# A change to a kernel

A Trainium2 kernel in Tile for eight cores. Each change is traced through the code before it is run; then its result is given, and at the end why.

## The inputs

From the reference program:

~~~python
D_MODEL = 2048
BATCH = 1
SEQ = 512
DEPTH = 1
HEAD_DIM = 128
MIX_W = D_MODEL
RET_HEADS = (MIX_W // 2) // HEAD_DIM
RET_W = RET_HEADS * HEAD_DIM
RET_CHUNK = 128
DSA_HEADS = (MIX_W // 2) // HEAD_DIM
DSA_KV_HEADS = 2
DSA_W = DSA_HEADS * HEAD_DIM
DSA_KV_W = DSA_KV_HEADS * HEAD_DIM
IDX_HEADS = 16
IDX_DIM = 64
TOPK_MAX = 256
Q_BLOCK = 128
D_FF = 4 * D_MODEL
N_MOD = 6
IN_SPLITS = (RET_W, RET_W, RET_W, RET_W,
             DSA_W, DSA_KV_W, DSA_KV_W,
             IDX_HEADS * IDX_DIM, IDX_DIM, IDX_HEADS)
IN_WIDTH = sum(IN_SPLITS)
EPS = 1e-6
kernel_name = "hybrid_retention_dsa_adaln_block"
_drawn_inputs = setup_float32
def setup_float32(seed: int = 0) -> dict:
    key = jax.random.key(0)
    ks = jax.random.split(key, 16)
    nrm = jax.random.normal
    f32 = jnp.float32
    return {
        "x": nrm(ks[0], (BATCH, SEQ, D_MODEL), f32),
        "c": nrm(ks[1], (BATCH, D_MODEL), f32),
        "w_ada": nrm(ks[2], (DEPTH, D_MODEL, N_MOD * D_MODEL), f32) * (0.5 * D_MODEL ** -0.5),
        "b_ada": nrm(ks[3], (DEPTH, N_MOD * D_MODEL), f32) * 0.01,
        "norm1_g": 1.0 + 0.02 * nrm(ks[4], (DEPTH, D_MODEL), f32),
        "norm2_g": 1.0 + 0.02 * nrm(ks[5], (DEPTH, D_MODEL), f32),
        "w_in": nrm(ks[6], (DEPTH, D_MODEL, IN_WIDTH), f32) * (D_MODEL ** -0.5),
        "ret_beta": 1.0 + 0.02 * nrm(ks[7], (DEPTH, RET_W), f32),
        "q_norm_g": 1.0 + 0.02 * nrm(ks[8], (DEPTH, HEAD_DIM), f32),
        "k_norm_g": 1.0 + 0.02 * nrm(ks[9], (DEPTH, HEAD_DIM), f32),
        "idx_k_norm_g": 1.0 + 0.02 * nrm(ks[10], (DEPTH, IDX_DIM), f32),
        "dsa_beta": 1.0 + 0.02 * nrm(ks[11], (DEPTH, DSA_W), f32),
        "w_out": nrm(ks[12], (DEPTH, MIX_W, D_MODEL), f32) * (MIX_W ** -0.5),
        "w_mlp1": nrm(ks[13], (DEPTH, D_MODEL, D_FF), f32) * (D_MODEL ** -0.5),
        "w_mlp2": nrm(ks[14], (DEPTH, D_FF, D_MODEL), f32) * (D_FF ** -0.5),
    }
def setup_float32(seed=0):
    import zlib
    import numpy as np
    out = dict(_drawn_inputs(seed))
    spreads = {}
    factors = {'b_ada': 3.281,
     'norm1_g': 8.0,
     'norm2_g': 21.226,
     'ret_beta': 36.558,
     'q_norm_g': 8.0,
     'k_norm_g': 8.0,
     'idx_k_norm_g': 8.0,
     'dsa_beta': 25.912}
    for name, (base, spread) in spreads.items():
        noise = np.random.default_rng([zlib.crc32(name.encode()), seed]).standard_normal(out[name].shape)
        drawn = base * np.exp(spread * noise) if base else spread * noise
        out[name] = __import__('jax').numpy.asarray(drawn.astype(out[name].dtype))
    for name, factor in factors.items():
        out[name] = (out[name] * factor).astype(out[name].dtype)
    return out
def setup_inputs():
    return {k: jnp.asarray(v).astype(jnp.bfloat16) for k, v in setup_float32(0).items()}
~~~

## The kernel

This version passes the check below. Parts that the changes do not touch are left out, as marked.

~~~python
import numpy as np
import ml_dtypes
from concourse import bass, mybir
BF = mybir.dt.bfloat16
F16 = mybir.dt.float16
F32 = mybir.dt.float32
OP = mybir.AluOpType
AF = mybir.ActivationFunctionType
AX = mybir.AxisListType
ENG = mybir.EngineType
EPS = 1e-6
NEG = -1e30
# ... lines 13 to 74 left out
def kernel(tc, ins, outs):
# ... lines 76 to 93 left out
    ):
        def T(shape, dt, name, pool_=per):
            return pool_.tile(shape, dt, name=name)
        def acc(name="acc"):
            return psa.tile([128, 512], F32, name=name, tag="acc")
# ... lines 99 to 102 left out
        def view(base, off, shape, dt):
            n = int(np.prod(shape[1:])) * (2 if dt == F32 else 1)
            ap = base[:, off : off + n]
            ap = ap if dt == BF else ap.bitcast(dt)
            if len(shape) == 3:
                ap = ap.rearrange("p (a b) -> p a b", a=shape[1])
            return ap
        arena = T([128, 32768], BF, "arena")
        U = [T([128, 4096], BF, f"U{h}") for h in range(2)]
        wout = T([128, 16, 256], BF, "wout")
        x = [arena[:, 2048 * q : 2048 * (q + 1)].rearrange("p (a d) -> p a d", a=4) for q in range(4)]
        xT = arena[:, 8192:16384].rearrange("p (k t) -> p k t", k=16)
        aAG = [arena[:, 16384 * h : 16384 * (h + 1)].rearrange("p (c r f) -> p c r f", c=4, r=8) for h in range(2)]
        slotAG = [arena[:, 16384 + 2048 * h : 18432 + 2048 * h].rearrange("p (r f) -> p r f", r=8) for h in range(2)]
        slot16 = [slotAG[h].bitcast(F16) for h in range(2)]
        yrAG = [arena[:, 24576 + 2048 * h : 26624 + 2048 * h].rearrange("p (r f) -> p r f", r=8) for h in range(2)]
        ydAG = [arena[:, 28672 + 2048 * h : 30720 + 2048 * h].rearrange("p (r f) -> p r f", r=8) for h in range(2)]
        uAG = [U[h][:].rearrange("p (r f) -> p r f", r=8) for h in range(2)]
        outAG = [[U[h][:, 2048 * t : 2048 * (t + 1)].rearrange("p (r f) -> p r f", r=8) for t in range(2)] for h in range(2)]
# ... lines 122 to 128 stand in the diff
        wi2 = [b2.tile([128, 16, 128], BF, name=f"wi2_{i}", offset=4096 * i) for i in range(4)]
        xg = b2.tile([128, 16, 512], BF, name="xg", offset=16384)
        order = tc.manual_schedule(engines={ENG.SP, ENG.PE, ENG.DVE, ENG.Activation, ENG.Pool})
# ... lines 132 to 138 stand in the diff
            def AG(out, in_, pat="R p f -> S p R f"):
                s = cc.sems[nsem[0]]
                nsem[0] += 1
                inc = cc.remote_dma_broadcast_einops(out, in_, remote_sem=s, repeat=pat)
                cc.wait_inc(s, inc, acquire=[out])
            def A2A(out, in_):
                s = cc.sems[nsem[0]]
                nsem[0] += 1
                inc = cc.remote_dma_broadcast_einops(out, in_, remote_sem=s, rearrange="R p S f -> S p R f")
                cc.wait_inc(s, inc, acquire=[out])
# ... lines 149 to 156 left out
            ta = T([128, 640], F16, "ta")
# ... lines 158 to 191 left out
            aselh = [ta[:, 256:384], ta[:, 384:512]]
            swapm = ta[:, 512:640]
            cos, sin = tcs[:, 0:512], tcs[:, 512:1024]
            idb = idt[:]
            rep = [tb[:, 128 * g : 128 * (g + 1)] for g in range(4)]
            sel16 = tb[:, 512:544]
            sgn, ff, f1, A1, A2, f6 = (pc[:, i : i + 1] for i in range(6))
            ones32 = T([128, 128], F32, "ones32")
# ... lines 200 to 211 left out
            id32 = T([128, 128], F32, "id32")
# ... lines 213 to 244 left out
            def ada(m, wt_):
                ps = mps("adaps")
                for j in range(2):
                    for k in range(16):
                        pe.matmul(ps[:, 2 * j : 2 * j + 2], wt_[:, k, 128 * j : 128 * (j + 1)], chl[:, k, :], start=k == 0, stop=k == 15)
                sb = rot.tile([128, 4], F32, name="adasb", tag="adasb")
                dve.tensor_copy(sb[:], ps[:, 0:4])
                for j in range(2):
                    r_ = dve.scalar_tensor_tensor(mods[:, m, j : j + 1], sb[:, 2 * j : 2 * j + 1], cols[:, 16 + 6 * j + m : 17 + 6 * j + m], sb[:, 2 * j + 1 : 2 * j + 2], op0=OP.add, op1=OP.add)
                return r_
# ... lines 255 to 276 left out
            gp = T([128, 16], F32, "gp")
            gpf = T([128, 16], F32, "gpf")
            psG, p_iq, p_sl, p_dq = acc("psG"), acc("p_iq"), acc("p_sl"), acc("p_dq")
            def xt(q):
                for kk in range(4):
                    k = 4 * q + kk
                    ps = scp("xtp", BF)
                    for a in range(4):
                        pe.transpose(ps[:, 128 * a : 128 * (a + 1)], x[q][:, a, 128 * kk : 128 * (kk + 1)], idb)
                    if kk % 2 == 0:
                        dve.tensor_copy(xT[:, k, :], ps[:])
                    else:
                        act.copy(xT[:, k, :], ps[:])
            def gram(q):
                for k in range(4 * q, 4 * q + 4):
                    for a in range(4):
                        xa = xT[:, k, 128 * a : 128 * (a + 1)]
                        pe.matmul(psG[:, 128 * a : 128 * (a + 1)], xa, xa, start=(k == 0 and a == 0), stop=(k == 15 and a == 3))
            wlo = [view(U[1], 2048 * c, [128, 16, 128], F16) for c in range(2)]
            wd = b1.tile([128, 16, 128], F16, name="wd", offset=28672)
            whs = {}
            def prep(q):
                for k in range(4 * q, 4 * q + 4):
                    w = wi1t[q]
                    wh = rot.tile([128, 2, 128], F16, name="wh", tag="wh", bufs=4)
                    whs[k] = wh
                    act.activation(wh[:], w[:, 0:2, k % 4, :], AF.Copy, scale=gp[:, k : k + 1])
                    for c in (1, 0):
                        dve.scalar_tensor_tensor(wlo[c][:, k, :], w[:, c, k % 4, :], (gp, gpf)[c][:, k : k + 1], wh[:, c, :], op0=OP.mult, op1=OP.subtract)
            def mm_sl(q):
                for k in range(4 * q, 4 * q + 4):
                    pe.matmul(p_sl[:], wlo[1][:, k, :], xT[:, k, :], start=k == 0, stop=k == 15)
            def mm_hi(q):
                for k in range(4 * q, 4 * q + 4):
                    pe.matmul(p_iq[:], whs[k][:, 0, :], xT[:, k, :], start=k == 0, stop=False)
# ... lines 312 to 375 stand in the diff
            dve.tensor_tensor(sh1[:, :, 1], sh1f, sh1[:, :, 0], op=OP.subtract)
            bias = T([128, 7], F32, "bias")
            def biases(lo, blocks):
# ... lines 379 to 383 left out
                sb = rot.tile([128, 8], F32, name="biassb", tag="biassb")
                dve.tensor_copy(sb[:, 0 : 2 * n], ps[:, 0 : 2 * n])
                sv = sb[:, 0 : 2 * n].rearrange("p (i two) -> p i two", two=2)
                dve.tensor_tensor(bias[:, lo : lo + n], sv[:, :, 0], sv[:, :, 1], op=OP.add)
            def w1col(c):
                return lambda k: wi1t[k // 4][:, c, k % 4, :]
# ... lines 390 to 397 stand in the diff
            def gen_qk():
                for i in range(2):
                    p_qk[i] = acc(f"p_qk{i}")
                    for k in range(16):
                        pe.matmul(p_qk[i][:], wi2[i][:, k, :], xg[:, k, :], start=k == 0, stop=False)
                        yield
            g_qk = gen_qk()
            def fill(g, n):
                for _ in range(n):
# ... lines 407 to 413 stand in the diff
                return rot.tile([128, 256], F32, name=name, tag=name, bufs=bufs)
            class H:
                pass
            P = [H(), H()]
            def half(h):
                return slice(256 * h, 256 * (h + 1))
            def slot1(h):
                o = P[h]
                o.vs = tmp("vs")
                dve.scalar_tensor_tensor(o.vs[:], rms_b[:, half(h)], bias[:, 1:2], p_sl[:, half(h)], op0=OP.mult, op1=OP.add)
                sq = tmp("sq")
                act.activation(sq[:], o.vs[:], AF.Square)
                pe.matmul(pss_[h][:, 0:256], onesA[:], sq[:], start=False, stop=True)
            def rs_of(ps):
                m2 = tmp("m2")
                act.activation(m2[:], ps[:, 0:256], AF.Ln)
                act.activation(m2[:], m2[:], AF.Exp, scale=-0.5)
                return m2
            def slot2(h):
                o = P[h]
                m2 = rs_of(pss_[h])
                sv = tmp("sv", 1)
# ... lines 436 to 446 stand in the diff
                act.activation(sq[:], p_dq[:, half(h)], AF.Square)
                o.psd = mps("msq_d")
                pe.matmul(o.psd[:, 0:256], idE[:], rms2[:, half(h)], start=True, stop=False)
                pe.matmul(o.psd[:, 0:256], onesD[:], sq[:], start=False, stop=True)
# ... lines 451 to 484 stand in the diff
            dve.tensor_copy(colC[:], colps[:, 0:14])
            dsab = colC[:, 0:8]
# ... lines 487 to 496 stand in the diff
            def throttled(d, n=2):
                if len(bulk) >= n:
                    after(d, bulk[-n])
                bulk.append(d)
            def load_ada2(m, t_):
                for kh in range(2):
                    throttled(sp(out=t_[:, 8 * kh : 8 * kh + 8, :], in_=wada[:, 8 * kh : 8 * kh + 8, bass.ds(pid * 256 + m * 2048, 256)]))
            d_ = load_wi2(2)
            after(d_, last)
            bulk.append(d_)
# ... lines 507 to 514 stand in the diff
            w1in = ins["w_mlp1"][0].rearrange("(k p) c -> p k c", p=128)
            w2in = ins["w_mlp2"][0].rearrange("(k p) c -> p k c", p=128)
            w1h = [b1.tile([128, 16, 512], BF, name=f"w1_{i}", offset=16384 * i) for i in range(2)]
# ... lines 518 to 524 stand in the diff
            vg = [view(U[1], 1024 + 512 * g, [128, 4, 128], F16) for g in range(2)]
            iqq = [view(U[1], 2048 + 512 * h, [128, 256], F32).rearrange("p (b r j) -> p b r j", b=2, r=8) for h in range(2)]
            qq = [view(U[1], 3072 + 256 * h, [128, 256], F16).rearrange("p (b r j) -> p b r j", b=2, r=8) for h in range(2)]
            orig = [view(arena, 20480 + 512 * h, [128, 256], F32) for h in range(2)]
            wk = [view(arena, 21504 + 512 * h, [128, 256], F32) for h in range(2)]
            L = [view(arena, 22528 + 256 * h, [128, 128], F32) for h in range(2)]
            Z = [view(arena, 23040 + 256 * h, [128, 128], F32) for h in range(2)]
            pool.memset(orig[1][:, 192:256], LOW)
            def ik1(h):
                o = P[h]
                o.psk = mps("psk")
                for i, r in enumerate((4, 5, 6)):
                    pe.matmul(o.psk[:, 0:256], selik, slot16[h][:, r, :], start=i == 0, stop=i == 2)
                o.sq = tmp("sq")
                act.activation(o.sq[:], o.psk[:, 0:256], AF.Square)
            def ik2(h):
                o = P[h]
                ps = mps("ikms")
                pe.matmul(ps[:, 0:256], blk, o.sq[:], start=True, stop=True)
                o.rs = tmp("m2")
                act.activation(o.rs[:], ps[:, 0:256], AF.Ln, bias=epsc[:])
                act.activation(o.rs[:], o.rs[:], AF.Exp, scale=-0.5)
            def ik3(h):
                dve.scalar_tensor_tensor(ik[:, half(h)], P[h].psk[:, 0:256], idxg, P[h].rs[:], op0=OP.mult, op1=OP.mult)
            def hw1(h):
# ... lines 550 to 561 stand in the diff
                h, bb, nk = b // 2, b % 2, 128 * (b + 1)
                r_ = []
                for e in range(2):
                    pr = slice(64 * e, 64 * e + 64)
                    psc = scp("psc")
                    pe.matmul(psc[:, 0:nk], iqq[h][pr, bb].rearrange("p r j -> p (r j)"), ik[pr, 0:nk], start=True, stop=True)
                    r = view(arena, 12288 + 2048 * (b % 2) + 1024 * e, [128, 512], F32)
                    act.activation(r[:, 0:nk], psc[:, 0:nk], AF.Relu)
                    r_.append(r)
                return r_
            def wsum(b, r_, pscore, g0):
                h, bb = b // 2, b % 2
                w = 64 * (b + 1)
                for hf in range(2):
                    po = pscore[32 * (g0 + hf) : 32 * (g0 + hf) + 32, 0:w]
                    for e in range(2):
                        pe.matmul(po, S32[h][:, 2 * e + bb, :], r_[e][:, w * hf : w * (hf + 1)], start=e == 0, stop=(e == 1 and hf == 0))
                    if hf == 1:
                        pe.matmul(po[:, w - 128 : w], sel16, cbt[:], start=False, stop=True)
            def gen_sort(h):
# ... lines 582 to 596 left out
            ydin = [T([128, 8, 2, 16], BF, f"ydin{h}") for h in range(2)]
            def vtrans(h):
                for g in range(2):
                    ps = mps("vtp", F16)
                    for c in range(2):
                        pe.transpose(ps[:, 128 * c : 128 * (c + 1)], slot16[h][:, 2 + g, 128 * c : 128 * (c + 1)], id16)
                    act.copy(vg[g][:, 2 * h : 2 * h + 2, :], ps[:, 0:256].rearrange("p (c d) -> p c d", c=2))
            def gen_dsa(b):
                h, bb, nk = b // 2, b % 2, 128 * (b + 1)
                psl = scp("psl")
                for g in range(2):
                    q = qq[h][:, bb, 4 * g : 4 * g + 4, :].rearrange("p r j -> p (r j)")
                    for hh in range(h + 1):
                        lo, hi = 256 * hh, min(nk, 256 * (hh + 1))
# ... lines 611 to 621 left out
                sm = rot.tile([128, 1], F32, name="sm", tag="sm")
                act.activation(p[:, 0:nk], psl[:, 0:nk], AF.Exp, bias=nmx[:], accum_out=sm[:])
                yield
                rs = rot.tile([128, 1], F32, name="rs", tag="rs")
                dve.reciprocal(rs[:], sm[:])
                dve.tensor_scalar(p[:, 0:nk], p[:, 0:nk], rs[:], None, op0=OP.mult)
                pst = mps("pst", F16)
                for c in range(b + 1):
                    pe.transpose(pst[:, 128 * c : 128 * (c + 1)], p[:, 128 * c : 128 * (c + 1)], id16)
                pT = rot.tile([128, 512], F16, name="pT", tag="pT")
                act.copy(pT[:, 0:nk], pst[:, 0:nk])
# ... lines 633 to 637 left out
                dve.tensor_tensor(ydin[h][:, :, bb, :], pso[:, 0:128].rearrange("p (h j) -> p h j", h=8), dsab.unsqueeze(2).to_broadcast([128, 8, 16]), op=OP.mult)
                yield
            rot_qk = [view(arena, 3072 + 512 * i, [128, 512], BF) for i in range(2)]
# ... lines 641 to 647 stand in the diff
                ps = mps("swp")
                pe.matmul(ps[:], swapm, rv16[i], start=True, stop=True)
                act.copy(swb[i], ps[:])
            def rotate3(i):
                dve.tensor_tensor(rv16[i], rv16[i], cos, op=OP.mult)
                dve.tensor_tensor(swb[i], swb[i], sin, op=OP.mult)
                dve.tensor_tensor(rot_qk[i], rv16[i], swb[i], op=OP.add)
            rv = view(arena, 4096, [128, 4, 128], F16)
# ... lines 656 to 665 stand in the diff
                    pvg[a] = acc(f"pvg{a}")
                    for k in range(16):
                        for i in range(2):
# ... lines 669 to 675 stand in the diff
            def gate(h):
                lo = 256 * h
                sgf = sg.rearrange("p a d -> p (a d)")[:, lo : lo + 256]
                e_ = sge[:, lo : lo + 256]
                dve.tensor_scalar(e_, sgf, -80.0, None, op0=OP.max)
                act.activation(e_, e_, AF.Exp, scale=-1.0)
                act.activation(e_, e_, AF.Ln, bias=1.0)
                act.activation(e_, e_, AF.Exp, scale=-1.0)
                dve.tensor_tensor(sgf, sgf, e_, op=OP.mult)
            sS = [view(arena, 6656 + (0, 512, 896, 1152)[i], [128, 512 - 128 * i], BF) for i in range(4)]
            def ret_scores(i):
                N = 512 - 128 * i
                ps = scp("psS")
                pe.matmul(ps[:, 0:N], rot_qk[1][:, 128 * i : 128 * (i + 1)], rot_qk[0][:, 128 * i : 512], start=True, stop=True)
                dve.scalar_tensor_tensor(sS[i], ps[:, 0:N], rstdc[:, i : i + 1], D[:, 0:N], op0=OP.mult, op1=OP.mult)
            yrin = [T([128, 256], BF, f"yrin{h}") for h in range(2)]
            def gen_ret(j):
# ... lines 693 to 695 left out
                st = rot.tile([128, 6], F32, name="st", tag="st")
                mv = rot.tile([128, 2], F32, name="mv", tag="mv")
                dve.bn_stats(st[:], pso[:, 0:128])
                dve.bn_aggr(mv[:], st[:])
                lr = rot.tile([128, 1], F32, name="lr", tag="lr")
                act.activation(lr[:], mv[:, 1:2], AF.Ln, bias=mse[:, j : j + 1])
                act.activation(lr[:], lr[:], AF.Exp, scale=-0.5)
                sgr = rot.tile([128, 128], F32, name="sgr", tag="sgr")
                act.activation(sgr[:], sg[:, j, :], AF.Copy, scale=lr[:])
                yield
                y = rot.tile([128, 128], BF, name="y", tag="y")
                dve.scalar_tensor_tensor(y[:], pso[:, 0:128], mv[:, 0:1], sgr[:], op0=OP.subtract, op1=OP.mult)
                pst = scp("pst_r", BF)
                pe.transpose(pst[:, 0:128], y[:], idb)
                act.activation(yrin[j // 2][:, 128 * (j % 2) : 128 * (j % 2 + 1)], pst[:, 0:128], AF.Copy, scale=retb)
                if j % 2 == 1:
# ... lines 712 to 817 stand in the diff
            w2c = [None] * 4
            for i in range(3):
                w2c[i] = b2.tile([128, 16, 256], BF, name=f"w2_{i}", offset=8192 * i)
                for kh in range(2):
                    throttled(sp(out=w2c[i][:, 8 * kh : 8 * kh + 8, :], in_=w2in[:, 16 * i + 8 * kh : 16 * i + 8 * kh + 8, :]))
            wg2 = b2.tile([128, 16, 256], BF, name="wg2", offset=24576)
# ... lines 824 to 829 left out
            def wout_a(h):
                pm[h] = acc("pm")
                for j in range(2):
                    for k in range(8):
                        pe.matmul(pm[h][:, 256 * j : 256 * (j + 1)], wout[:, k, 128 * j : 128 * (j + 1)], yrAG[h][:, k, :], start=(j == 0 and k == 0), stop=False)
            def wout_b(h):
                yd = ydAG[h].rearrange("p c (h b j) -> p h b c j", h=8, b=2)
                for j in range(2):
                    for k in range(8):
# ... lines 839 to 846 stand in the diff
                    dve.tensor_scalar(u[:, j, :], x1[:, j, hs], g2s[:, j : j + 1], None, op0=OP.mult)
                AG(uAG[h], u[:].rearrange("p j t -> p (j t)"))
                ps = mps("ssqp")
                for t in range(2):
                    for j in range(2):
                        pe.matmul(ps[:, t : t + 1], sq[:, j, 128 * t : 128 * (t + 1)], onesb[:], start=j == 0, stop=j == 1)
                si = T([128, 2], F32, f"ssqi{h}")
                dve.tensor_copy(si[:], ps[:, 0:2])
                AG(ssqAG[h][:], si[:])
            def norm_x1(h):
                m = T([128, 2], F32, f"m{h}")
                dve.tensor_reduce(m[:], ssqAG[h][:].rearrange("p r t -> p t r"), axis=AX.X, op=OP.add)
                dve.tensor_scalar(m[:], m[:], 1.0 / 2048, EPS, op0=OP.mult, op1=OP.add)
# ... lines 860 to 862 left out
                act.activation(ln[:], ln[:], AF.Exp, scale=0.5)
                ps = mps("rms2p")
                for t in range(2):
                    dve.tensor_scalar(dg[:, 2 * h + t, :], id32[:], ln[:, t : t + 1], None, op0=OP.mult)
                    pe.matmul(ps[:, 128 * t : 128 * (t + 1)], ones32[:], dg[:, 2 * h + t, :], start=True, stop=True)
                act.copy(rms2b[h][:], ps[:, 0:256])
            x1t = T([128, 4, 256], BF, "x1t")
            def x1_tok(h):
                for t in range(2 * h, 2 * h + 2):
                    ps = scp("x1tp", BF)
                    for j in range(2):
                        pe.transpose(ps[:, 128 * j : 128 * (j + 1)], x1[:, j, 128 * t : 128 * (t + 1)], idb)
                    act.copy(x1t[:, t, :], ps[:, 0:256])
            b2c = T([128, 8], F32, "b2c")
            def mlp1(h, f, ain):
# ... lines 878 to 884 stand in the diff
                for c in range(4):
                    ain = rot.tile([128, 2, 256], BF, name="ain", tag="ain", bufs=3)
                    for i in range(2):
# ... lines 888 to 890 left out
                    AG(aAG[h][:, c], ain[:].rearrange("p i t -> p (i t)"))
            g2b = T([128, 256], F32, "g2b")
            def mlp2(h, t):
                py = acc("py")
                for c in range(4):
# ... lines 896 to 902 stand in the diff
                AG(outAG[h][t], ob[:])
                r0 = 256 * h + 128 * t
                nc.sync.dma_start(out=outs[0][0, r0 : r0 + 128, :].rearrange("p (r f) -> p r f", r=8), in_=outAG[h][t])
# ... lines 906 to 912 stand in the diff
            x1_tok(0)
            norm_x1(0)
            fill(g_sB, 2)
# ... lines 916 to 922 left out
            d2, d3 = gen_dsa(2), gen_dsa(3)
            def hook(f):
                if f == 0:
                    fill(g_sB, 3)
                elif f == 1:
                    fill(g_sB, 4)
                elif f == 2:
                    fill(g_sB, 99)
# ... lines 931 to 935 left out
                    fill(d2, 1)
                    fill(d3, 1)
                elif f == 5:
# ... lines 939 to 944 stand in the diff
            w2c[3] = b2.tile([128, 16, 256], BF, name="w2_3", offset=24576)
            for kh in range(2):
                throttled(sp(out=w2c[3][:, 8 * kh : 8 * kh + 8, :], in_=w2in[:, 48 + 8 * kh : 56 + 8 * kh, :]))
            psg = mps("psg")
            for i in range(2):
                dve.tensor_scalar(dg[:, i, :], id32[:], mods[:, 5, i : i + 1], None, op0=OP.mult)
                pe.matmul(psg[:, 128 * i : 128 * (i + 1)], ones32[:], dg[:, i, :], start=True, stop=True)
            act.copy(g2b[:], psg[:, 0:256])
# ... lines 953 to 959 left out
~~~

## The check

Each version is built for the chip and then run in the instruction-level simulator with its race detector on. The run must end, and the outputs must be finite and agree with the reference within bounds. A version can fail by a data race, a semaphore race, a deadlock, NaN or inf, wrong values, a read of memory that it has not written, or a refusal by the build. The simulator fills memory that was never written with NaN and refuses most reads of bytes that still belong to an earlier tile. Tile gives a tile its slot at its first write; tiles of one tag take their slots in the order in which the code first writes them, while other ready work may be reordered; a deadlock over slots is found when the kernel is built. The race detector takes semaphore waits and drains, with what follows from them, as order. Queue order serves between TensorE's matmuls and transposes, except in the row-tile case below; on another engine it does not order a compute instruction's write after an earlier compute instruction's read, whatever the distance. It also counts as data races, when nothing orders them, two engines on one PSUM bank and 32-partition quadrant, reads included; two matmuls from different row tiles of one tiling mode into one bank and quadrant; and two Pool instructions in which different Q7 cores both read or both write the same 16 partitions, the cores being counted from each operand's start partition. A wait on an engine's compute instruction covers its earlier compute instructions. Most reads of SBUF or PSUM bytes last written under another tensor's name are refused, padding included.

## Change 1, to the kernel above

~~~diff
--- before.py
+++ after.py
@@ -122,7 +122,8 @@
         sc1AG = T([128, 8, 2], F32, "sc1AG")
         sh1AG = T([128, 8, 2], F32, "sh1AG")
         sh2AG = T([128, 8, 2], F32, "sh2AG")
-        a2aO = [T([128, 8, 64], F32, f"a2aO{h}") for h in range(2)]
+        a2aO = [T([128, 8, 48], F32, f"a2aO{h}") for h in range(2)]
+        a2aQ = T([128, 8, 32], F32, "a2aQ")
         ssqAG = [T([128, 8, 2], F32, f"ssqAG{h}") for h in range(2)]
         wi1t = [b1.tile([128, 3, 4, 128], BF, name=f"wi1_{q}", offset=3072 * q) for q in range(4)]
         wad = [b1.tile([128, 16, 256], BF, name=f"wad{i}", offset=12288 + 8192 * i) for i in range(2)]
@@ -132,7 +133,7 @@
         with order, tc.collective(
             replica_groups=[list(range(8))],
             shared_outs=[arena[:, 16384:], arena[:, 0:16384], U[0][:], U[1][:], sc1AG[:], sh1AG[:], sh2AG[:]]
-            + [t[:] for t in a2aO + ssqAG],
+            + [t[:] for t in a2aO + ssqAG + [a2aQ]],
             sems=32,
         ) as cc:
             nsem = [0]
@@ -312,64 +313,63 @@
             def mm_lo(q):
                 for k in range(4 * q, 4 * q + 4):
                     pe.matmul(p_iq[:], wlo[0][:, k, :], xT[:, k, :], start=False, stop=False)
-            def mk_wd(q, n=4):
-                for k in range(4 * q, 4 * q + n):
-                    act.activation(wd[:, k, :], wi1t[k // 4][:, 2, k % 4, :], AF.Copy, scale=gp[:, k : k + 1])
+            def mk_wd(q):
+                for k in range(4 * q, 4 * q + 4):
+                    dve.tensor_scalar(wd[:, k, :], wi1t[k // 4][:, 2, k % 4, :], gp[:, k : k + 1], None, op0=OP.mult)
             def mm_dq(q):
                 for k in range(4 * q, 4 * q + 4):
                     pe.matmul(p_dq[:], wd[:, k, :], xT[:, k, :], start=k == 0, stop=False)
             def make_xg(q):
                 for k in range(4 * q, 4 * q + 4):
                     dve.tensor_scalar(xg[:, k, :], xT[:, k, :], gp[:, k : k + 1], None, op0=OP.mult)
+            dg0 = view(arena, 4096, [128, 4, 128], F32)
             dg = T([128, 4, 128], F32, "dg")
             ms = T([128, 4], F32, "ms")
             rms_b, rms2 = (view(U[0], 1024 * i, [128, 512], F32) for i in range(2))
             xt(0)
             dve.scalar_tensor_tensor(gp[:], sc1AG[:].rearrange("p r j -> p (r j)"), 1.0, n1c, op0=OP.add, op1=OP.mult)
             dve.tensor_scalar(gpf[:], gp[:], ff, None, op0=OP.mult)
+            gram(0)
             prep(0)
-            gram(0)
+            xt(1)
             mm_sl(0)
             mm_hi(0)
-            xt(1)
-            mm_lo(0)
+            gram(1)
             make_xg(0)
             prep(1)
-            gram(1)
+            mm_lo(0)
             mm_sl(1)
             mm_hi(1)
-            mk_wd(0)
-            mm_dq(0)
-            mm_lo(1)
-            make_xg(1)
-            mk_wd(1)
             m0 = ada(0, wad[1])
             AG(sh1AG[:], mods[:, 0, :])
-            mm_dq(1)
+            make_xg(1)
             xt(2)
+            mm_lo(1)
+            gram(2)
             prep(2)
-            gram(2)
-            mm_sl(2)
-            mm_hi(2)
-            mm_lo(2)
-            make_xg(2)
             act.activation(onesA[:], ones32[:], AF.Copy, scale=A1)
             act.activation(idA2[:], id32[:], AF.Copy, scale=A2)
+            mm_sl(2)
             xt(3)
+            mm_hi(2)
             gram(3)
             rmsps = mps("rmsps")
             for h in range(2):
                 sl_ = slice(256 * h, 256 * (h + 1))
-                dgh = dg[:, 2 * h : 2 * h + 2, :]
-                dve.tensor_tensor(dgh, psG[:, sl_].rearrange("p (a d) -> p a d", a=2), id32[:].unsqueeze(1).to_broadcast([128, 2, 128]), op=OP.mult)
-                pe.matmul(rmsps[:, sl_], ones32[:], dgh.rearrange("p a d -> p (a d)"), start=True, stop=True)
+                dve.tensor_tensor(dg0[:, 2 * h : 2 * h + 2, :], psG[:, sl_].rearrange("p (a d) -> p a d", a=2), id32[:].unsqueeze(1).to_broadcast([128, 2, 128]), op=OP.mult)
+            prep(3)
+            mm_lo(2)
+            for h in range(2):
+                sl_ = slice(256 * h, 256 * (h + 1))
+                pe.matmul(rmsps[:, sl_], ones32[:], dg0[:, 2 * h : 2 * h + 2, :].rearrange("p a d -> p (a d)"), start=True, stop=True)
                 act.activation(rms_b[:, sl_], rmsps[:, sl_], AF.Ln, scale=1.0 / 2048, bias=epsc[:])
                 act.activation(rms_b[:, sl_], rms_b[:, sl_], AF.Exp, scale=0.5)
-            prep(3)
-            mm_sl(3)
             for h in range(2):
                 sl_ = slice(256 * h, 256 * (h + 1))
                 dve.tensor_scalar(rms2[:, sl_], rmsps[:, sl_], 1.0 / 2048, EPS, op0=OP.mult, op1=OP.add)
+            mm_sl(3)
+            rb16 = T([128, 512], BF, "rb16")
+            dgb = T([128, 5, 128], BF, "dgb")
             sh1 = T([128, 16, 2], BF, "sh1")
             sh1f = sh1AG[:].rearrange("p r j -> p (r j)")
             dve.tensor_copy(sh1[:, :, 0], sh1f)
@@ -390,8 +390,6 @@
             pss_ = [scp("msq_s0"), scp("msq_s1")]
             for h in range(2):
                 pe.matmul(pss_[h][:, 0:256], idA2[:], rms2[:, 256 * h : 256 * (h + 1)], start=True, stop=False)
-            dve.tensor_reduce(ms[:], dg[:], axis=AX.X, op=OP.add)
-            dve.tensor_scalar(ms[:], ms[:], 1.0 / 2048, EPS, op0=OP.mult, op1=OP.add)
             biases(1, [w1col(1)])
             dve.tensor_tensor(bias[:, 1:2], bias[:, 1:2], f1, op=OP.mult)
             p_qk = [None, None]
@@ -407,7 +405,8 @@
                     if next(g, "end") == "end":
                         return
             slot_in = [view(arena, 256 * h, [128, 256], F16) for h in range(2)]
-            a2aI = [view(U[0], 2048 + 1024 * h, [128, 8, 64], F32) for h in range(2)]
+            a2aI = [view(U[0], 2048 + 768 * h, [128, 8, 48], F32) for h in range(2)]
+            a2aQI = view(U[0], 3584, [128, 8, 32], F32)
             def own(ap):
                 return ap.rearrange("p (b s j) -> p b s j", b=2, s=8)
             def tmp(name, bufs=2):
@@ -436,11 +435,15 @@
                 dve.scalar_tensor_tensor(sv[:], o.vs[:], sgn, m2[:], op0=OP.mult, op1=OP.mult)
                 hi = rot.tile([128, 256], F16, name="hi", tag="hi", bufs=1)
                 dve.tensor_copy(hi[:], sv[:])
-                dve.scalar_tensor_tensor(slot_in[h], hi[:], f6, sv[:], op0=OP.mult, op1=OP.add)
+                r_ = dve.scalar_tensor_tensor(slot_in[h], hi[:], f6, sv[:], op0=OP.mult, op1=OP.add)
                 AG(slotAG[h], slot_in[h].bitcast(BF))
+                return r_
             def add_bias(pp, c, i):
                 dve.tensor_scalar(dg[:, i, :], id32[:], bias[:, c : c + 1], None, op0=OP.mult)
                 pe.matmul(pp[:], dg[:, i, :], rms_b, start=False, stop=True)
+            def add_bias16(pp, c, i):
+                dve.tensor_scalar(dgb[:, i, :], idb, bias[:, c : c + 1], None, op0=OP.mult)
+                pe.matmul(pp[:], dgb[:, i, :], rb16[:], start=False, stop=True)
             def dq1(h):
                 o = P[h]
                 sq = tmp("sq")
@@ -451,34 +454,33 @@
             def iq_out(h):
                 iv = a2aI[h][:, :, 0:32].rearrange("p s (b j) -> p b s j", b=2)
                 act.copy(iv, own(p_iq[:, half(h)]))
+                k16 = a2aI[h].bitcast(F16)
+                act.copy(k16[:, :, 64:96].rearrange("p s (b j) -> p b s j", b=2), own(slot_in[h]))
+                A2A(a2aO[h][:], a2aI[h])
             def q_out(h):
                 m2 = rs_of(P[h].psd)
-                k16 = a2aI[h].bitcast(F16)
-                act.copy(k16[:, :, 96:128].rearrange("p s (b j) -> p b s j", b=2), own(slot_in[h]))
-                qv = k16[:, :, 64:96].rearrange("p s (b j) -> p b s j", b=2)
+                k16 = a2aQI.bitcast(F16)
+                qv = k16[:, :, 32 * h : 32 * h + 32].rearrange("p s (b j) -> p b s j", b=2)
                 for b in range(2):
                     ts = slice(256 * h + 128 * b, 256 * h + 128 * (b + 1))
                     r_ = dve.scalar_tensor_tensor(
                         qv[:, b], p_dq[:, ts].rearrange("p (s j) -> p s j", s=8), gqk[:], own(m2[:])[:, b], op0=OP.mult, op1=OP.mult)
-                A2A(a2aO[h][:], a2aI[h])
                 return r_
+            mk_wd(0)
+            mk_wd(1)
             mm_hi(3)
             slot1(0)
+            slot1(1)
             mm_lo(3)
-            slot1(1)
+            slot2(0)
+            biases(0, [w1col(0)])
+            add_bias(p_iq, 0, 1)
+            last = slot2(1)
+            dve.tensor_copy(rb16[:], rms_b)
             mk_wd(2)
-            mm_dq(2)
-            slot2(0)
-            slot2(1)
             mk_wd(3)
-            mm_dq(3)
-            biases(2, [w1col(2)])
-            biases(0, [w1col(0)])
-            add_bias(p_dq, 2, 0)
-            dq1(0)
-            dq1(1)
-            add_bias(p_iq, 0, 1)
-            make_xg(3)
+            iq_out(0)
+            iq_out(1)
             colps = scp("colps2", BF)
             pe.transpose(colps[:, 0:14], rowsC[:], idb[0:14, 0:14])
             colC = T([128, 14], F32, "colC")
@@ -487,10 +489,9 @@
             retb, qg, kg, idxg = (colC[:, i : i + 1] for i in (8, 9, 10, 11))
             gqk = T([128, 1], F32, "gqk")
             dve.scalar_tensor_tensor(gqk[:], qg, 128 ** -0.5, kg, op0=OP.mult, op1=OP.mult)
-            iq_out(0)
-            q_out(0)
-            iq_out(1)
-            last = q_out(1)
+            make_xg(3)
+            mm_dq(0)
+            mm_dq(1)
             xo = T([128, 2, 512], BF, "xo")
             sp(out=xo[:], in_=xT[:, bass.ds(pid * 2, 2), :])
             bulk = []
@@ -507,8 +508,8 @@
             throttled(load_wi2(3))
             throttled(sp(out=tcs[:], in_=dcs[:, :]))
             throttled(sp(out=D[:], in_=dpd[bass.ds(pid, 1), :, :].rearrange("o p f -> p (o f)")))
-            wad2 = arena[:, 8192:12288].rearrange("p (k c) -> p k c", k=16)
-            load_ada2(2, wad2)
+            wad2 = [arena[:, 8192 + 4096 * i : 12288 + 4096 * i].rearrange("p (k c) -> p k c", k=16) for i in range(2)]
+            load_ada2(2, wad2[0])
             wo_in = ins["w_out"][0].rearrange("(k p) c -> p k c", p=128)
             for kh in range(2):
                 throttled(sp(out=wout[:, 8 * kh : 8 * kh + 8, :], in_=wo_in[:, 8 * kh : 8 * kh + 8, :]))
@@ -518,7 +519,6 @@
             def load_w1(i):
                 for kh in range(4):
                     throttled(sp(out=w1h[i][:, 4 * kh : 4 * kh + 4, :], in_=w1in[:, 4 * kh : 4 * kh + 4, 512 * i : 512 * (i + 1)]))
-            load_w1(0)
             def w1(k, f):
                 return w1h[f // 4][:, k, 128 * (f % 4) : 128 * (f % 4 + 1)]
             ik = view(U[1], 0, [128, 512], F32)
@@ -550,12 +550,15 @@
                 iv = a2aO[h][:, :, 0:32].rearrange("p r (b j) -> p b r j", b=2)
                 act.copy(iqq[h], iv)
                 a16 = a2aO[h][:].bitcast(F16)
-                act.copy(qq[h], a16[:, :, 64:96].rearrange("p r (b j) -> p b r j", b=2))
                 psw = scp("psw")
                 for e in range(2):
                     for i, r in enumerate((4, 5, 6)):
-                        pe.matmul(psw[:, 32 * e : 32 * e + 32], aselh[e], a16[:, r, 96:128], start=i == 0, stop=i == 2)
+                        pe.matmul(psw[:, 32 * e : 32 * e + 32], aselh[e], a16[:, r, 64:96], start=i == 0, stop=i == 2)
                 P[h].psw = psw
+            def qq_copy():
+                a16 = a2aQ[:].bitcast(F16)
+                for h in range(2):
+                    act.copy(qq[h], a16[:, :, 32 * h : 32 * h + 32].rearrange("p r (b j) -> p b r j", b=2))
             def hw2(h):
                 dve.tensor_tensor(S32[h][:, :, 0:16], P[h].psw[:, 0:64].rearrange("p (a j) -> p a j", a=4), mask16.unsqueeze(1).to_broadcast([128, 4, 16]), op=OP.mult)
             def scores(b, name):
@@ -641,7 +644,7 @@
             rv16 = [view(arena, 1024 + 512 * i, [128, 512], BF) for i in range(2)]
             def rotate1(i):
                 pp = p_qk[i]
-                add_bias(pp, 3 + i, 2 + i)
+                add_bias16(pp, 3 + i, 1 + i)
                 act.copy(rv16[i], pp[:])
             swb = [view(arena, 6656 + 512 * i, [128, 512], BF) for i in range(2)]
             def rotate2(i):
@@ -656,10 +659,9 @@
             sg = view(arena, 4608, [128, 4, 128], F32)
             sge = view(arena, 5632, [128, 512], F32)
             rstdc = T([128, 4], F32, "rstdc")
-            dgv = view(arena, 2048, [128, 256], F32)
             def bias_vg():
                 for i in range(2):
-                    dve.tensor_scalar(dgv[:, 128 * i : 128 * (i + 1)], id32[:], bias[:, 5 + i : 6 + i], None, op0=OP.mult)
+                    dve.tensor_scalar(dgb[:, 3 + i, :], idb, bias[:, 5 + i : 6 + i], None, op0=OP.mult)
             pvg = [None] * 4
             def gen_vg():
                 for a in range(4):
@@ -669,7 +671,7 @@
                             pe.matmul(pvg[a][:, 128 * i : 128 * (i + 1)], xg[:, k, 128 * a : 128 * (a + 1)], wi2[2 + i][:, k, :], start=(k == 0 and i == 0), stop=False)
                         if k % 2 == 1:
                             yield
-                    pe.matmul(pvg[a][:, 0:256], rms_b[:, 128 * a : 128 * (a + 1)], dgv, start=False, stop=True)
+                    pe.matmul(pvg[a][:, 0:256], rb16[:, 128 * a : 128 * (a + 1)], dgb[:, 3:5, :].rearrange("p a d -> p (a d)"), start=False, stop=True)
             def vg_out(a):
                 act.activation(rv[:, a, :], pvg[a][:, 0:128], AF.Copy, scale=rstdc[:, a : a + 1])
                 act.activation(sg[:, a, :], pvg[a][:, 128:256], AF.Copy, scale=rstdc[:, a : a + 1])
@@ -712,106 +714,105 @@
                     AG(yrAG[j // 2], yrin[j // 2][:])
                 yield
             mse = T([128, 4], F32, "mse")
+            ik1(0)
+            mm_dq(2)
+            ik2(0)
+            ik1(1)
+            hw1(0)
+            ik3(0)
+            hw2(0)
+            mm_dq(3)
+            ik2(1)
+            psA = acc("pscoreA")
+            r1 = scores(1, "a")
+            hw1(1)
+            ik3(1)
+            hw2(1)
+            wsum(1, r1, psA, 0)
+            act.copy(orig[0][0:64, 0:128], psA[0:64, 0:128])
+            g_sA = gen_sort(0)
+            biases(2, [w1col(2)])
+            load_w1(0)
+            fill(g_sA, 1)
+            add_bias16(p_dq, 2, 0)
+            fill(g_sA, 1)
+            r2 = scores(2, "b")
+            dq1(0)
+            dq1(1)
+            psB = acc("pscoreB")
+            wsum(2, r2, psB, 0)
+            act.copy(orig[1][0:64, 0:192], psB[0:64, 0:192])
+            r3 = scores(3, "c")
+            fill(g_sA, 3)
+            q_out(0)
+            q_out(1)
+            A2A(a2aQ[:], a2aQI)
+            dve.tensor_reduce(ms[:], dg0, axis=AX.X, op=OP.add)
+            dve.tensor_scalar(ms[:], ms[:], 1.0 / 2048, EPS, op0=OP.mult, op1=OP.add)
             dve.tensor_scalar(mse[:], ms[:], EPS, None, op0=OP.mult)
             act.activation(rstdc[:], ms[:], AF.Ln)
             act.activation(rstdc[:], rstdc[:], AF.Exp, scale=-0.5)
-            fill(g_qk, 10)
-            ik1(0)
-            fill(g_qk, 2)
-            ik2(0)
-            hw1(0)
-            ik3(0)
-            hw2(0)
-            fill(g_qk, 4)
-            psA = acc("pscoreA")
-            r1 = scores(1, "a")
-            fill(g_qk, 3)
-            ik1(1)
-            wsum(1, r1, psA, 0)
-            act.copy(orig[0][0:64, 0:128], psA[0:64, 0:128])
-            g_sA = gen_sort(0)
-            ik2(1)
-            hw1(1)
-            fill(g_sA, 1)
-            ik3(1)
-            hw2(1)
-            fill(g_sA, 1)
-            r2 = scores(2, "b")
+            fill(g_qk, 8)
+            wsum(3, r3, psB, 2)
+            act.copy(orig[1][64:128, :], psB[64:128, 0:256])
+            load_ada2(4, wad2[1])
+            fill(g_sA, 2)
+            fill(g_qk, 12)
+            vtrans(0)
+            qq_copy()
             fill(g_qk, 99)
             biases(3, [lambda k, i=i: wi2[i][:, k, :] for i in range(2)])
-            psB = acc("pscoreB")
-            wsum(2, r2, psB, 0)
-            act.copy(orig[1][0:64, 0:192], psB[0:64, 0:192])
-            fill(g_sA, 1)
+            fill(g_sA, 2)
             rotate1(0)
             rotate1(1)
+            d0 = gen_dsa(0)
+            fill(d0, 1)
+            biases(5, [lambda k, i=i: wi2[i][:, k, :] for i in (2, 3)])
+            bias_vg()
+            g_vg = gen_vg()
+            fill(g_vg, 4)
             fill(g_sA, 1)
-            r3 = scores(3, "c")
             rotate2(0)
-            vtrans(0)
-            wsum(3, r3, psB, 2)
-            act.copy(orig[1][64:128, :], psB[64:128, 0:256])
             rotate2(1)
-            d0 = gen_dsa(0)
-            fill(g_sA, 1)
-            fill(d0, 1)
-            g_vg = gen_vg()
-            biases(5, [lambda k, i=i: wi2[i][:, k, :] for i in (2, 3)])
-            fill(g_sA, 1)
-            bias_vg()
-            rotate3(0)
-            fill(g_sA, 1)
-            fill(g_vg, 4)
             fill(d0, 1)
             fill(g_vg, 5)
             vg_out(0)
             fill(g_sA, 1)
+            fill(d0, 1)
+            fill(g_sA, 2)
+            fill(g_vg, 6)
+            fill(g_sA, 99)
+            d1 = gen_dsa(1)
+            fill(d1, 1)
+            rotate3(0)
+            vtrans(1)
+            fill(g_vg, 3)
+            vg_out(1)
             rotate3(1)
-            fill(g_sA, 1)
-            fill(d0, 1)
+            fill(d1, 1)
+            gate(0)
             for i in range(2):
                 ret_scores(i)
-                fill(g_sA, 1)
+            fill(d1, 1)
+            AG(ydAG[0], ydin[0][:].rearrange("p h b j -> p (h b j)"))
+            rr = [gen_ret(j) for j in range(4)]
+            fill(rr[0], 1)
+            fill(rr[1], 1)
+            fill(g_vg, 6)
+            fill(rr[0], 1)
+            fill(rr[1], 1)
+            ada(2, wad2[0])
+            ada(4, wad2[1])
+            g_sB = gen_sort(1)
+            fill(g_sB, 1)
             fill(g_vg, 9)
-            vg_out(1)
-            gate(0)
-            fill(g_sA, 1)
-            rr = [gen_ret(j) for j in range(4)]
-            fill(g_vg, 4)
-            fill(g_sA, 1)
-            fill(rr[0], 1)
-            fill(g_sA, 1)
-            fill(rr[1], 1)
-            fill(g_vg, 5)
             vg_out(2)
-            fill(g_sA, 1)
-            fill(rr[0], 1)
-            fill(g_sA, 1)
-            fill(rr[1], 1)
-            fill(g_sA, 99)
+            fill(g_sB, 1)
             fill(g_vg, 99)
             vg_out(3)
-            d1 = gen_dsa(1)
-            fill(d1, 1)
-            vtrans(1)
-            for i in range(2, 4):
-                ret_scores(i)
-            gate(1)
-            fill(d1, 1)
-            fill(rr[2], 1)
-            fill(d1, 1)
-            AG(ydAG[0], ydin[0][:].rearrange("p h b j -> p (h b j)"))
-            fill(rr[3], 1)
-            fill(rr[2], 1)
-            fill(rr[3], 1)
-            ada(2, wad2)
-            g_sB = gen_sort(1)
-            wsc2 = b2.tile([128, 16, 256], BF, name="wsc2", offset=16384)
             wsh2 = b2.tile([128, 16, 256], BF, name="wsh2", offset=24576)
-            load_ada2(4, wsc2)
             load_ada2(3, wsh2)
             load_w1(1)
-            ada(4, wsc2)
             gate1 = mods[:, 2, :]
             g2s = T([128, 2], F32, "g2s")
             dve.scalar_tensor_tensor(g2s[:], mods[:, 4, :], 1.0, colC[:, 12:14], op0=OP.add, op1=OP.mult)
@@ -839,8 +840,8 @@
                         pe.matmul(pm[h][:, 256 * j : 256 * (j + 1)], wout[:, 8 + k, 128 * j : 128 * (j + 1)], yd[:, k], start=False, stop=(j == 1 and k == 7))
             def resid(h):
                 hs = half(h)
-                u = rot.tile([128, 2, 256], BF, name="u", tag="u", bufs=1)
-                sq = rot.tile([128, 2, 256], BF, name="sqx", tag="sqx", bufs=1)
+                u = rot.tile([128, 2, 256], BF, name="u", tag="vs")
+                sq = rot.tile([128, 2, 256], BF, name="sqx", tag="sq")
                 for j in range(2):
                     dve.scalar_tensor_tensor(x1[:, j, hs], pm[h][:, 256 * j : 256 * (j + 1)], gate1[:, j : j + 1], xo[:, j, hs], op0=OP.mult, op1=OP.add)
                     act.activation(sq[:, j, :], x1[:, j, hs], AF.Square)
@@ -878,7 +879,7 @@
                 pz = acc("pz")
                 for k in range(16):
                     pe.matmul(pz[:, 0:256], w1(k, f), uAG[h][:, k // 2, 256 * (k % 2) : 256 * (k % 2 + 1)], start=k == 0, stop=k == 15)
-                zz = rot.tile([128, 256], F32, name="zz", tag="zz")
+                zz = rot.tile([128, 256], F32, name="zz", tag="m2")
                 dve.scalar_tensor_tensor(zz[:], rms2b[h][:], b2c[:, f : f + 1], pz[:, 0:256], op0=OP.mult, op1=OP.add)
                 dve.scalar_tensor_tensor(ain[:, f % 2, :], zz[:], 0.0, zz[:], op0=OP.max, op1=OP.mult)
             def mlp1_half(h, hook=None):
@@ -896,7 +897,7 @@
                     for r in range(8):
                         for i in range(2):
                             pe.matmul(py[:, 0:256], aAG[h][:, c, r, 256 * i + 128 * t : 256 * i + 128 * (t + 1)], w2(8 * r + 2 * c + i), start=(c, r, i) == (0, 0, 0), stop=(c, r, i) == (3, 7, 1))
-                o1 = rot.tile([128, 256], F32, name="o1", tag="zz")
+                o1 = rot.tile([128, 256], F32, name="o1", tag="m2")
                 dve.scalar_tensor_tensor(o1[:], py[:, 0:256], rstd2[h][:, t : t + 1], g2b[:], op0=OP.mult, op1=OP.mult)
                 ob = rot.tile([128, 256], BF, name="ob", tag="ob")
                 dve.tensor_tensor(ob[:], o1[:], x1t[:, 2 * h + t, :], op=OP.add)
@@ -906,7 +907,13 @@
             wout_a(0)
             wout_b(0)
             resid(0)
-            wout_a(1)
+            for i in range(2, 4):
+                ret_scores(i)
+            gate(1)
+            fill(rr[2], 1)
+            fill(rr[3], 1)
+            fill(rr[2], 1)
+            fill(rr[3], 1)
             ada(3, wsh2)
             AG(sh2AG[:], mods[:, 3, :])
             load_ada2(5, wg2)
@@ -939,6 +946,7 @@
                     fill(d3, 1)
                     AG(ydAG[1], ydin[1][:].rearrange("p h b j -> p (h b j)"))
             mlp1_half(0, hook)
+            wout_a(1)
             wout_b(1)
             resid(1)
             ada(5, wg2)
~~~

### Trace

1. The hunks in diff order.
 - `a2aO` shrinks to `[128,8,48]`; new `a2aQ [128,8,32]`, added to `shared_outs`.
 - Front phase reordered: `mk_wd` moves from ACT to DVE, `dg0` is an F32 view at arena 4096, the calls of `xt/gram/prep/mm_*/make_xg/mk_wd` are rearranged, and `rb16` and `dgb` are new.
 - The `ms` reduction leaves its old place.
 - `a2aI`/`a2aQI` are re-laid in U[0].
 - `slot2` returns its last DVE instruction; `add_bias16` is new.
 - `iq_out` now sends the A2A with the slot halves; `q_out` fills `a2aQI`. The middle call list is rewritten.
 - `mm_dq(0..1)` precede the bulk loads.
 - `wad2` becomes two arena views; `load_w1(0)` moves later.
 - `hw1` indices change, `qq_copy` is new; `rotate1`, `bias_vg`, `gen_vg` use bf16 biases.
 - The main call list is rewritten; `wsc2` is gone.
 - `u`, `sqx`, `zz`, `o1` move to tags `vs`, `sq`, `m2`.
 - `ret_scores(2..3)`, `gate(1)`, `rr[2..3]` and `wout_a(1)` move later.

2. A2A shapes. `a2aI[h]` is 8·48 F32 = 768 BF elements: U[0] 2048..2816 and 2816..3584. `a2aQI` is 512 elements: 3584..4096, ending exactly at U[0]'s 4096. In F16 a row of `a2aI` has 96 elements; `k16[:, :, 64:96]` is written and `a16[:, r, 64:96]` read. A row of `a2aQ` has 64; 32h..32h+32 is written by `q_out(h)` and read by `qq_copy`. Indices agree. The three visible transfers take three entries of `cc.sems`; the listed gathers and exchanges come to 28, within `sems=32`.

3. `dg0`: 4·128 F32 = 1024 elements, arena 4096..5120, inside x[2] (4096..6144). x[2] is last read by `xt(2)`, and `dg0` is written from psG after `gram(3)`, which follows. Does anything overwrite it before `tensor_reduce(ms[:], dg0, ...)`? `rv` (4096..4608) and `sg` (4608..5632) are written by `vg_out`, later. `slot_in` is 0..512. It closes.

4. The `wh` tag has four slots. `prep(1)` needs the slots of k=0..3, read by `mm_hi(0)`, which precedes it; `mm_hi(1)` precedes `prep(2)`, `mm_hi(2)` precedes `prep(3)`. PE reaches `mm_hi(2)` after `xt(3)`, whose ACT copies stand before `prep(3)`. No cycle.

5. Each reordered family is counted over q = 0,1,2,3.
 - `xt`: 0,1,2,3. `gram`: 0,1,2,3. `prep`: 0,1,2,3.
 - `mm_sl`: 0,1,2,3. `mm_hi`: 0,1,2, then 3 after `mk_wd(1)`. `mm_lo`: 0,1,2, then 3.
 - `mk_wd`: 0,1, then 2 and 3 (context lines). `mm_dq`: 0,1 before `xo`, 2 after `ik1(0)`, 3 after `hw2(0)`.
 - `make_xg`: `make_xg(0)` is a context line after `gram(1)`; `+ make_xg(1)` follows the `sh1AG` gather; `+ make_xg(3)` follows `gqk`. The line `- make_xg(2)` stands between `- mm_lo(2)` and the `onesA` activation. Is there a plus line for it elsewhere?

6. Search of the added lines. After `prep(2)` the new text runs: `onesA`, `idA2`, `mm_sl(2)`, `xt(3)`, `mm_hi(2)`, `gram(3)`, `rmsps`, the dg0 products, `prep(3)`, `mm_lo(2)`, the rms loops, `mm_sl(3)`. The middle list has `mk_wd`, `mm_hi(3)`, `slot1`, `mm_lo(3)`, `slot2`, `biases`, `add_bias`, `rb16`, `iq_out`. The main list from `mse` on has none. Lines left out are untouched by the change, and the old version's call was the removed one. So `make_xg(2)` is never called.

7. What that call wrote: `dve.tensor_scalar(xg[:, k, :], xT[:, k, :], gp...)` for k = 8..11. `xg` is `b2.tile([128,16,512])` at byte 16384. With calls 0, 1 and 3, columns k=0..7 and 12..15 are written. Columns 8..11, bytes 16384 + 8·1024 = 24576 to 28672, have no writer under the name `xg`. The next printed owners of those bytes, `wsh2` and `wg2` at 24576, come after the uses of `xg` and under other names.

8. First read. `gen_qk` runs `pe.matmul(p_qk[i][:], wi2[i][:, k, :], xg[:, k, :], ...)` for k in 0..15 with one yield per k. `fill(g_qk, 8)` covers k = 0..7, all written. `fill(g_qk, 12)` begins at k=8 and reads `xg[:, 8, :]`, never written. `gen_vg` would do the same in `xg[:, k, 128*a : ...]`. The bytes hold NaN, or an earlier b2 tile's data if an unprinted line used that place; either way it is a read of unwritten memory. K accumulates in PSUM, so every column of p_qk is affected.

9. Remaining places, briefly. `wad2[0]` (8192..12288) covers xT k=0..7; `mm_dq(0)`, `mm_dq(1)` and `make_xg` precede its load. `wad2[1]` (12288..16384) covers k=8..15 and the `scores` buffers; `mm_dq(3)` and `wsum(3)` precede it. `load_w1(0)` lies over `wi1t`, whose last reader `biases(2, [w1col(2)])` is just before.

10. PSUM slots: `psk(0)`, `psk(1)` and `ikms` overlap, but `ik3(0)` frees the first before `ik2(1)`. Both `msq_d` tiles stay live over `fill(g_sA, 3)`; whether the sort uses that tag is in lines left out, so that stays open. `acc` slots: `p_qk` is released by `rotate1` before `gen_vg`.

11. `gen_vg` counts: 8 yields per a, so a finishes at 9, 17, 25, 33. Fills reach 9 before `vg_out(0)`, 18 before `vg_out(1)`, 33 before `vg_out(2)`. `dgb` index 0 serves dq, 1..2 `rotate1`, 3..4 `bias_vg`, each written before use. `u` and `sqx` are 1024 bytes, like the F32 tiles of `vs` and `sq`.

12. Weighing. The layouts, slot orders and arena reuse that can be followed close. The missing `make_xg(2)` holds on every schedule and is met at `gen_qk`'s k=8, before any output exists. The forecast is a refused or NaN-valued read of never-written `xg` bytes; NaN reaching an output is the same fault seen later.

Verdict before the run: it reads memory that it has not written, or goes out of bounds (chance of passing: 3 in 100).

### Result

The version read memory that it had not written, or went out of bounds.

~~~text
concourse.bass_interp.WorkerFailure: Worker process crashed during simulation: 1 (exit code 1), 2 (exit code 1), 3 (exit code 1), 4 (exit code 1), 5 (exit code 1), 6 (exit code 1), 7 (exit code 1), 8 (exit code 1)
Worker 1 raised RuntimeError: Attempt to read data for sbuf tensor xg_137 (id: 28) accessed memory that's uninitialized
(The other workers' errors are in this exception's `raised`, and on stderr.)
~~~

## Trying a fix

Steps 5 to 8 already found the fault. The message's `xg_137` on worker 1 is the tile `xg`; the removed `make_xg(2)` alone wrote its columns k = 8..11, and `gen_qk` reads k = 8 in `fill(g_qk, 12)`. The repair restores that call after `prep(2)`, before `scores(2, "b")` reuses xT's bytes.

~~~diff
--- before.py
+++ after.py
@@ -350,4 +350,5 @@
             act.activation(onesA[:], ones32[:], AF.Copy, scale=A1)
             act.activation(idA2[:], id32[:], AF.Copy, scale=A2)
+            make_xg(2)
             mm_sl(2)
             xt(3)
~~~

All four `make_xg` calls now precede `gen_qk`, `gen_vg` and the bias products. `xt(2)` has written the xT columns by then, and the four added DVE instructions take no new slot or semaphore. The build had already passed, so slot deadlock is unlikely. What remains is what the crash hid: the bf16 biases against the value bounds, and a race in the reused arena and U[0] regions. Fill counts and reuse close where printed, so a pass is favoured. Chance of passing: 80 in 100.

The patched version passed the check.

The run confirms that the restored `make_xg(2)` cures the fault, and the check found no second one behind it; the patched version was not run on a chip. It gives up no printed part of the change. The forecast's "the bias products" is too wide: `biases(1, [w1col(1)])`, `biases(0, [w1col(0)])` and `add_bias(p_iq, 0, 1)` stand before `make_xg(3)`. They do not read `xg`. The check asks for no other mending.

## Why change 1 failed

The deciding rule is in the stated check: a read of memory that the version has not written is refused. Before the change, a `make_xg(2)` between `mm_lo(2)` and the `onesA` activation wrote the slice before either generator read it.

By the code, a chip would be harmed too: four of sixteen k-terms of `p_qk` and `pvg` would come from whatever bytes lay there. Not run.

The trace in hindsight. The forecast before the run of the change was right. Steps 5 to 8 decided it and hold: they count each call family over q and then follow `xg[:, 8, :]` to the second fill of `g_qk`. Step 2's "come to 28" rests partly on left-out lines: the printed `AG` and `A2A` lines make 27 if `mlp1_half` runs for both halves and `mlp2` for all four blocks, and neither those remaining calls nor the gather of `sc1AG` is printed. Step 10 rested on the slot counts of the PSUM helpers, which are left out, and it left the two `msq_d` tiles open. The patched version keeps that order and passed, so no slot cycle and no detected race came from it. For the layouts of steps 2, 3, 9 and 11 the pass speaks for the simulator only. The trace named no second fault, and the run showed none.

To carry over. When a change reshuffles calls of a helper that fills one part of a tile each time, list the arguments of its calls in the new text, here 0 to 3, and check that every slice the reader loops over still has a writer before that read.
